# A change to a kernel

A Trainium2 kernel in raw Bass. Each change is traced through the code before it is run; then its result is given, and at the end why.

## The inputs

From the reference program:

~~~python
D_MODEL = 1024
BATCH = 1
SEQ = 256
DEPTH = 1
PLE_DIM = 256
EPS = 1e-6
GDN_HEADS = 8
GDN_DK = 128
GDN_DV = 128
GDN_CONV = 4
GDN_CHUNK = 64
GDN_QK = GDN_HEADS * GDN_DK
GDN_V = GDN_HEADS * GDN_DV
FOX_HEADS = 16
FOX_HD = 64
FOX_W = FOX_HEADS * FOX_HD
FOX_QBLOCK = 128
N_EXPERTS = 64
TOP_K = 8
D_EXPERT = 256
D_SHARED = 256
ROUTED_SCALE = 2.5
MOE_TOKEN_BLOCK = 128
IN_SPLITS = (2 * GDN_QK + GDN_V, GDN_V, GDN_HEADS, GDN_HEADS, 3 * FOX_W, FOX_HEADS, 2 * D_MODEL)
D_IN = 2 * GDN_QK + 2 * GDN_V + 2 * GDN_HEADS + 3 * FOX_W + FOX_HEADS + 2 * D_MODEL
kernel_name = 'hybrid_gdn_fox_moe_block'
_drawn_inputs = setup_inputs
def setup_inputs(seed: int = 0) -> dict:
    key = jax.random.key(seed)
    ks = jax.random.split(key, 32)
    f32 = jnp.float32
    L = DEPTH
    def nrm(k, shape, fan_in):
        return jax.random.normal(k, shape, f32) * (fan_in ** -0.5)
    def gain(k, shape):
        return 1.0 + 0.05 * jax.random.normal(k, shape, f32)
    dt = jnp.exp(jax.random.uniform(ks[5], (L, GDN_HEADS), f32, math.log(1e-3), math.log(0.1)))
    return {
        'x': jax.random.normal(ks[0], (BATCH, SEQ, D_MODEL), f32),
        'p': jax.random.normal(ks[1], (DEPTH, BATCH, SEQ, PLE_DIM), f32),
        'norm_mix': gain(ks[2], (L, D_MODEL)),
        'w_in': nrm(ks[3], (L, D_MODEL, D_IN), D_MODEL),
        'conv_w': nrm(ks[4], (L, GDN_CONV, 2 * GDN_QK + GDN_V), GDN_CONV),
        'a_log': jnp.log(jax.random.uniform(ks[6], (L, GDN_HEADS), f32, 1.0, 16.0)),
        'dt_bias': dt + jnp.log(-jnp.expm1(-dt)),
        'gdn_norm': gain(ks[7], (L, GDN_DV)),
        'fox_f_bias': 3.0 + 0.5 * jax.random.normal(ks[8], (L, FOX_HEADS), f32),
        'q_norm': gain(ks[9], (L, FOX_HD)),
        'k_norm': gain(ks[10], (L, FOX_HD)),
        'w_branch_gdn': nrm(ks[11], (L, GDN_V, D_MODEL), GDN_V),
        'w_branch_fox': nrm(ks[12], (L, FOX_W, D_MODEL), FOX_W),
        'w_out': nrm(ks[13], (L, D_MODEL, D_MODEL), D_MODEL),
        'norm_ffn': gain(ks[14], (L, D_MODEL)),
        'w_router': nrm(ks[15], (L, D_MODEL, N_EXPERTS), D_MODEL),
        'router_bias': 0.01 * jax.random.normal(ks[16], (L, N_EXPERTS), f32),
        'we_gate': nrm(ks[17], (L, N_EXPERTS, D_MODEL, D_EXPERT), D_MODEL),
        'we_up': nrm(ks[18], (L, N_EXPERTS, D_MODEL, D_EXPERT), D_MODEL),
        'we_down': nrm(ks[19], (L, N_EXPERTS, D_EXPERT, D_MODEL), D_EXPERT),
        'ws_gate': nrm(ks[20], (L, D_MODEL, D_SHARED), D_MODEL),
        'ws_up': nrm(ks[21], (L, D_MODEL, D_SHARED), D_MODEL),
        'ws_down': nrm(ks[22], (L, D_SHARED, D_MODEL), D_SHARED),
        'w_ple': nrm(ks[23], (L, PLE_DIM, D_MODEL), PLE_DIM),
        'ple_norm': gain(ks[24], (L, D_MODEL)),
        'ple_gate_norm': gain(ks[25], (L, D_MODEL)),
        'w_ple_gate': nrm(ks[26], (L, D_MODEL, D_MODEL), D_MODEL),
    }
def setup_inputs(seed=0):
    import zlib
    import numpy as np
    out = dict(_drawn_inputs(seed))
    spreads = {}
    factors = {'ple_norm': 3.012, 'ple_gate_norm': 7.603}
    for name, (base, spread) in spreads.items():
        noise = np.random.default_rng([zlib.crc32(name.encode()), seed]).standard_normal(out[name].shape)
        drawn = base * np.exp(spread * noise) if base else spread * noise
        out[name] = jnp.asarray(drawn.astype(out[name].dtype))
    for name, factor in factors.items():
        out[name] = (out[name] * factor).astype(out[name].dtype)
    return out
~~~

## The kernel

This version passes the check below. Parts that the changes do not touch are left out, as marked.

~~~python
from contextlib import ExitStack
import concourse.bass as bass
from concourse import mybir
P = 128
F32 = mybir.dt.float32
BF16 = mybir.dt.bfloat16
ALU = mybir.AluOpType
ACT = mybir.ActivationFunctionType
AX = mybir.AxisListType
S, D = 256, 1024
NT = S // P
KC = D // P
GH, DK = 8, 128
# ... lines 14 to 17 left out
BLK = 32
NB = P // BLK
MASKED = -1e30
C_QKV, C_Z, C_AB, C_FOX, C_F, C_MERGE = 0, 3072, 4096, 4112, 7184, 7200
WT = 512
A_SLOTS = 3
# ... lines 24 to 29 left out
TURNS = tuple(len(range(i, PAIRS, SLOTS)) for i in range(SLOTS))
R_CONV, R_NPG, R_GDN, R_QN, R_KN, R_ALL = 0, 96, 104, 105, 106, 107
R_NMIX = 112
def bc(ap, axis, n):
    v = ap.unsqueeze(axis)
    shape = list(v.shape)
    shape[axis] = n
# ... lines 37 to 47 stand in the diff
BESIDE_ATTENTION = (((M2_, 2), (M2_, 6)), ((M2_, 3), (M2_, 7)), ((M2_, 4), (YA_, 1)), ((YA_, 5), (YA_, 2)),
                    ((YA_, 6),), ((YA_, 3),), ((YA_, 7),), ((YA_, 4),))
OPENS = {1: "A", 5: "C", 6: "B", 4: "D"}
ALL_BANKS, PAIR_BANKS, HEAD_BANKS = tuple(range(8)), (0, 1, 2), (3, 4, 5, 6, 7)
LAST_BANKS = (1, 2, 3, 4, 5, 6, 7, 0)
def bank_fills():
    f = ["ncols", "xT.0.0", "xT.0.1", "xT.1.0", "xT.1.1"]
    f += ["qkv.0", "cols", "smallT", "qkv.1", "small", "qkv.2", "cum", "qkv.3", "gbT"]
    for c in range(4, 8):
        f += [f"qkv.{c}", f"gb.{c - 4}", TQ_BESIDE[c]]
# ... lines 58 to 66 stand in the diff
    for j in range(2):
        f += [f"o0.{j}", f"s1.{j}"]
    for j in range(2):
        f += [f"u1.{j}"]
# ... lines 71 to 77 stand in the diff
    g += [(f"s.{i}", HEAD_BANKS) for i in range(4)]
    for i in range(8):
        for p, k in BESIDE_ATTENTION[i]:
            if k in OPENS:
                g += [(f"{PAIRED[p]}.{OPENS[k]}", PAIR_BANKS)]
# ... lines 83 to 86 left out
    g += [(f"yf.{q}", PAIR_BANKS) for q in "ACBD"]
# ... lines 88 to 94 left out
    opened, turn, at = [0] * 8, {}, {}
# ... lines 96 to 99 left out
        at[name] = (b, opened[b])
        opened[b] += 1
    return at, opened
def program(nc, x, p, norm_mix, w_in, conv_w, a_log, dt_bias, gdn_norm, fox_f_bias, q_norm, k_norm,
# ... lines 104 to 106 left out
    with ctx:
# ... lines 108 to 111 left out
        bank = [ctx.enter_context(nc.psum_tensor(f"bank{i}", [P, 512], F32)) for i in range(8)]
# ... lines 113 to 139 left out
        def stats(n):
            lo = stat_used[0]
# ... lines 142 to 146 left out
        def at(lo, n):
            assert lo + n <= A_WORDS
            return arena[:, lo:lo + n]
        wring = [at(i * KC * WT, KC * WT).rearrange("p (c n) -> p c n", c=KC) for i in range(A_SLOTS)]
        R1 = A_SLOTS * KC * WT
        R2, RZ, RF = R1 + 6144, R1 + 12288, R1 + 14336
        TDT = RF + 6144
        TLT, TMT, TX, TV, TPB = (TDT + 2048 * i for i in range(1, 6))
        def prob(lo, n=16):
            return at(lo, n * P).rearrange("p (b t) -> p b t", b=n)
        qkvT = prob(R1, 48).rearrange("p (c n) t -> p c (n t)", n=NT)
        qk = at(R2, 4096).rearrange("p (n c) -> p n c", n=NT)
        vbeta = prob(R2 + 4096)
        zs = at(RZ, 2048).rearrange("p (n c) -> p n c", n=NT)
        fox = at(RF, 6144).rearrange("p (n c) -> p n c", n=NT)
        dT, lT, xi, vi = (prob(t) for t in (TDT, TLT, TX, TV))
# ... lines 163 to 165 left out
        NR = NB * 2 * GH
        lblk = at(TPB, BLK * BLK)[0:NR, :]
        xblk = at(TPB + BLK * BLK, BLK * BLK)[0:NR, :]
        vblk = at(TMT, BLK * BLK)[0:NR, :]
        rank1 = at(TMT + BLK * BLK, 256)[0:NR, :]
# ... lines 171 to 179 left out
        merge = at(R2, 4096).rearrange("p (n c) -> p n c", n=NT)
# ... lines 181 to 185 left out
        mix = at(R1 + 4096, 2048).rearrange("p (n c) -> p n c", n=NT)
        mixf = at(TDT, 2048).rearrange("p (n c) -> p n c", n=NT)
# ... lines 188 to 221 left out
        GBLOCKS = ((0, 0, 0, WT), (0, 1, WT, D), (1, 1, WT, D), (1, 0, 0, S), (1, 0, S, WT))
# ... lines 223 to 227 left out
        g1, g5 = (at(pair_at[1] + WT * i, WT) for i in range(2))
        def quarters(lo):
# ... lines 230 to 240 stand in the diff
        router_loaded = sem("router_loaded")
        first_loaded = sem("first_loaded")
        consts = sem("consts")
        zeroed = sem("zeroed")
        l_boxed, l_loaded = sem("l_boxed"), sem("l_loaded")
        solved, xv_boxed, xv_loaded = sem("solved"), sem("xv_boxed"), sem("xv_loaded")
# ... lines 247 to 257 left out
        geg = sem("geg")
        pick_made, gb_split, cf_split = sem("pick_made"), sem("gb_split"), sem("cf_split")
        bk_split = sem("bk_split")
        qkss, qkrinv = sem("qkss"), sem("qkrinv")
        d_ready, dexp_ready = sem("d_ready"), sem("dexp_ready")
        d_masked = sem("d_masked")
        scaled = sem("scaled")
        tq_copied = sem("tq_copied")
        oss, orinv, o_normed = sem("oss"), sem("orinv"), sem("o_normed")
        fss, frinv, f_normed = sem("fss"), sem("frinv"), sem("f_normed")
# ... lines 268 to 305 left out
        half_filled, kept, t_made, s_made = sem("half_filled"), sem("kept"), sem("t_made"), sem("s_made")
        ya_gated = sem("ya_gated")
        u_made, c11_made, activated = sem("u_made"), sem("c11_made"), sem("activated")
        place, opened = placed(bank_fills())
        def ps(name):
            return bank[place[name][0]]
        def wait_filled(eng, name):
            b, turn = place[name]
            eng.wait_ge(filled[b], turn + 1)
        def wait_drained(eng, name):
            b, turn = place[name]
# ... lines 317 to 338 stand in the diff
        rinv_x = [stats(NT) for _ in range(3)]
        dead_lo = stat_used[0]
# ... lines 341 to 343 left out
        beta = stats(16).rearrange("p (n c) -> p n c", n=NT)
        la = stats(48).rearrange("p (n c) -> p n c", n=NT)
        cs = stats(96)
        gb = stats(32)
        gtail = stats(16)
        eg_s = stats(16)
        et_s = stats(16)
        be_s = stats(16)
# ... lines 352 to 356 left out
        rq, rk = qk_ri[:, :, 0:GH], qk_ri[:, :, GH:2 * GH]
        gb_rest, cf_rest = t_s[:, 0, :], t_s[:, 1, :]
        rowsT = gbT[0:48, :].bitcast(BF16).rearrange("p (q t) -> p q t", q=2)
        gT3, bT3, cT3 = rowsT[:, 0, 0:P], rowsT[:, 0, P:S], rowsT[:, 1, :]
# ... lines 361 to 365 left out
        f_ss = sb("f_ss", [P, NT, 32])
# ... lines 367 to 378 left out
        def _(sp):
# ... lines 380 to 382 left out
            def load(t):
                src, c0, _ = wtiles[t]
                view = src.rearrange("(c q) n -> q c n", q=P)
                if t == 0:
                    sp.dma_start(wring[0][:, :, 0:S], view[:, :, c0:c0 + S]).then_inc(first_loaded, 16)
# ... lines 388 to 398 stand in the diff
                sp.dma_start(wring[t % A_SLOTS], view[:, :, c0:c0 + WT]).then_inc(w_loaded[t % A_SLOTS], 16)
            load(0)
# ... lines 401 to 403 left out
            for r, v in ((R_QN, q_norm), (R_KN, k_norm)):
                for half in range(2):
                    sp.dma_start(rv[r:r + 1, FD * half:FD * half + FD], v).then_inc(rows_loaded, 16)
            wv = w_in2.rearrange("(c q) n -> q c n", q=P)
# ... lines 408 to 416 left out
            def box_blocks():
                for j in range(4):
                    wait_drained(sp, f"bb.{j}")
                for r in range(NB):
                    v = lT[BLK * r:BLK * r + BLK, :, BLK * r:BLK * r + BLK]
                    sp.dma_start(lbox[r].rearrange("b k i -> k b i"), v).then_inc(l_boxed, 16)
                sp.wait_ge(l_boxed, 16 * NB)
                sp.dma_start(lblk, lbox.rearrange("r b k i -> (r b) (k i)")).then_inc(l_loaded, 16)
            def unbox_inverses():
# ... lines 426 to 432 stand in the diff
                        sp.dma_start(v[BLK * r:BLK * r + BLK, :, BLK * r:BLK * r + BLK], box[r].rearrange("b i j -> i b j")).then_inc(xv_loaded, 16)
# ... lines 434 to 440 stand in the diff
                wait_drained(sp, f"pv.{g}")
            sp.dma_start(p_t, p[0, 0].rearrange("(n q) c -> q n c", q=P)).then_inc(p_loaded, 16)
# ... lines 443 to 451 left out
            def load_last_up(s, pick):
                src = we_up[0, pick].rearrange("e (q c) f -> q e (c f)", c=KC)
                for i, done in enumerate((up_loaded[s], last_up_loaded)):
                    part = slice(EW // 2 * i, EW // 2 * (i + 1))
                    sp.dma_start(gu_in[s][:, 1, :, part], src[:, :, part]).then_inc(done, 16)
            def load_down(s, pick):
                sp.dma_start(d_in[s], we_down[0, pick].rearrange("e (q c) d -> q e (c d)", c=2)).then_inc(d_loaded[s], 16)
            def load_last_down(s, pick):
                src = we_down[0, pick].rearrange("e (q c) d -> q e (c d)", c=2)
                for i, done in enumerate((d_loaded[s], last_down_loaded)):
                    part = slice(EW // 2 * i, EW // 2 * (i + 1))
                    sp.dma_start(d_in[s][:, :, part], src[:, :, part]).then_inc(done, 16)
# ... lines 464 to 476 left out
            wait_drained(sp, "ya.D")
            sp.wait_ge(c11_made, YA_ + 1)
            load_gate_up(0, slice(0, 2))
            load(len(wtiles) - 1)
            wait_filled(sp, "yf.D")
            sp.dma_start(ngain, norm_ffn.to_broadcast([P, D])).then_inc(ngain_loaded, 16)
            load_gate(2, slice(4, 6))
            for n, j in BLOCKS:
                wait_drained(sp, f"mT.{n}.{j}")
            sp.dma_start(sgw, ws_gate[0].rearrange("(q c) f -> q c f", c=KC)).then_inc(sgw_loaded, 16)
            load_gate_up(1, slice(2, 4))
            sp.wait_ge(half_filled, 3 * WO_ + 3)
            sp.wait_ge(t_made, 4 * WO_ + 4)
            load_up(2, slice(4, 6))
            wait_filled(sp, "wo.B")
            load_down(2, slice(4, 6))
            def load_first_down(s, i, done):
                sp.dma_start(d_in[s][:, i:i + 1], we_down[0, 2 * s + i:2 * s + i + 1].rearrange("e (q c) d -> q e (c d)", c=2)).then_inc(done, 16)
# ... lines 495 to 535 left out
        def _(pool):
            g = nc.gpsimd
            steps = [0]
            def seq(ins):
                steps[0] += 1
                ins.then_inc(pool_step, 1)
                pool.wait_ge(pool_step, steps[0])
# ... lines 543 to 568 left out
            for k in range(3):
                ins = select(pick[:, :], pick[:, :], ALU.not_equal, 1.0, -16 * k, [[-1, 16]], 1)
# ... lines 571 to 577 stand in the diff
            g.memset(xblk[:, 0:BLK * BLK:BLK + 1], 1.0).then_inc(zeroed, 1)
            for i, (j, n) in enumerate(TQ_ORDER):
                pool.wait_ge(qkss, i + 1)
                v = qk_ri[:, n, 4 * j:4 * j + 4]
                seq(g.tensor_scalar(v, qk_ss[:, n, 4 * j:4 * j + 4], 1.0, EPS, ALU.mult, ALU.add))
                ins = g.tensor_tensor(v, v, nhalf[:, 0:4], ALU.pow)
                if j < 2:
# ... lines 585 to 590 stand in the diff
                g.tensor_tensor(f_ri[:, n, :], f_ri[:, n, :], nhalf[:, :], ALU.pow).then_inc(frinv, 1)
            pool.wait_ge(oss, 1)
            pool.wait_ge(qkrinv, 8)
# ... lines 594 to 607 left out
        def _(act):
            a = nc.scalar
            steps = [0]
            def seq(ins):
                steps[0] += 1
                ins.then_inc(act_step, 1)
                act.wait_ge(act_step, steps[0])
            def squares(k, src, junk, ready=None):
                for n in range(NT):
# ... lines 617 to 620 left out
                    a.activation(junk[:, n, :], src[:, n, :], ACT.Square, accum_out=ss_x[k][:, n:n + 1]).then_inc(sumsq, 1)
            def drain(name, dst, func=ACT.Copy, cols_used=512, **kw):
                wait_filled(act, name)
                a.activation(dst, ps(name)[:, 0:cols_used] if len(dst.shape) == 2 else
                             ps(name)[:, 0:cols_used].rearrange("p (a b) -> p a b", a=dst.shape[1]), func, **kw).then_inc(drained[place[name][0]], 1)
# ... lines 626 to 633 left out
            drain("smallT", narrowT, cols_used=S)
# ... lines 635 to 637 left out
            a.activation(beta, u_s[:, :, 8:16], ACT.Exp, scale=-1.0).then_inc(soft, 1)
            a.activation(nega[:, :], nega[:, :], ACT.Exp).then_inc(soft, 1)
            def turned(i):
                j, n = TQ_ORDER[i]
                nm = f"tq.{n}.{j}"
                if n == 1 or j > 1:
                    wait_filled(act, nm)
                    a.activation(qk[:, n, WT * j:WT * j + WT], ps(nm)[:, :], ACT.Copy).then_inc(tq_copied, 1)
                if i > 3:
                    act.wait_ge(qkss, i - 3)
                drain(nm, sq[i % 4], ACT.Square)
            for c in range(12):
# ... lines 650 to 654 left out
                if c == 8:
                    act.wait_ge(gstat, 1)
                    a.activation(eg_s, gb[:, 0:16], ACT.Exp).then_inc(geg, 1)
                    a.activation(et_s, gtail, ACT.Exp).then_inc(geg, 1)
# ... lines 659 to 667 stand in the diff
                    rows_ = slice(q + lo, q + lo + BLK)
                    ins = a.activation(dst(rows_, q), ps(name)[rows_, :].rearrange("p (b t) -> p b t", b=2 * GH), ACT.Copy, scale=scale)
                ins.then_inc(drained[place[name][0]], 1)
            def keep(p, i):
                act.wait_ge(half_filled, 3 * p + i + 1)
                a.activation((m1, m5)[i][p], ps(f"{PAIRED[p]}.{'AC'[i]}")[:, :], ACT.Copy).then_inc(kept, 1)
            def activate(p, func, n, j):
                name, v = PAIRED[p], result(p, n, j)
                if (n, j) == (0, 0):
                    drain(f"{name}.A", v, func)
                    return
                if n * j:
                    act.wait_ge(c11_made, p + 1)
# ... lines 681 to 686 stand in the diff
            halves("V5", lambda rows_, q: vi[rows_, :, q + BLK:q + 2 * BLK], 0, -1.0)
            keep(Z_, 1)
            for j in range(2):
                hi = slice(2 * BLK, P)
                wait_filled(act, f"P6.{j}")
                a.activation(p6[hi, GH * j:GH * j + GH, :], ps(f"P6.{j}")[hi, :].rearrange("p (b t) -> p b t", b=GH), ACT.Copy).then_inc(drained[place[f"P6.{j}"][0]], 1)
            activate(Z_, ACT.Silu, 0, 0)
            for j in range(2):
                lo = slice(0, 2 * BLK)
                wait_filled(act, f"V6.{j}")
                a.activation(vi[lo, GH * j:GH * j + GH, 2 * BLK:P], ps(f"V6.{j}")[lo, :].rearrange("p (b t) -> p b t", b=GH), ACT.Copy, scale=-1.0).then_inc(drained[place[f"V6.{j}"][0]], 1)
            activate(Z_, ACT.Silu, 0, 1)
            for j in range(2):
                hs = slice(4 * j, 4 * j + 4)
                drain(f"tg.{j}", qgT[:, hs, :])
                drain(f"wT.{j}", wTn[:, hs, :], scale=-1.0)
                drain(f"u0.{j}", u0[:, hs, :])
            for n, j in BLOCKS[2:]:
                activate(Z_, ACT.Silu, n, j)
            for j in range(2):
                drain(f"o0.{j}", oa[:, 0, WT * j:WT * j + WT])
                drain(f"s1.{j}", s1[:, 4 * j:4 * j + 4, :])
            for j in range(2):
                drain(f"u1.{j}", u1[:, 4 * j:4 * j + 4, :])
            for j in range(2):
                drain(f"o1.{j}", oa[:, 1, WT * j:WT * j + WT])
# ... lines 713 to 716 left out
            def head_columns(n):
                for j in range(4):
                    r = R_QN if j < 2 else R_KN
                    drain(f"fT.{n}.{j}", foxT[:, 4 * j:4 * j + 4, n * P:n * P + P], scale=cols[:, r:r + 1])
# ... lines 721 to 858 left out
        def _(pe):
# ... lines 860 to 865 left out
            def close(ins, name):
                ins.then_inc(filled[place[name][0]], 1)
# ... lines 868 to 883 left out
            def weights(k):
                pe.wait_ge(w_loaded[k % A_SLOTS], 16 * (k // A_SLOTS + 1))
                return wring[k % A_SLOTS]
            def half_product(o, lhs, rhs, fresh, chunks=range(HC)):
                for c in chunks:
                    ins = t.matmul(o[:, :], lhs[:, c, :], rhs[:, c, :], start=fresh and c == 0, stop=c == HC - 1, skip_group_check=not fresh)
                return ins
            def product(p, k):
                name, l = PAIRED[p], LEFT[p]
# ... lines 893 to 899 stand in the diff
                    pe.wait_ge(t_made, 4 * p + 1)
                    half_product(open_bank(f"{name}.C"), tok[l][0], wdif[p], True).then_inc(half_filled, 1)
                if k == 2:
                    pe.wait_ge(kept, 2 * p + 1)
                    close(half_product(ps(f"{name}.A"), a01, b10, False), f"{name}.A")
                if k == 6:
                    pe.wait_ge(s_made, 4 * l + 3)
                    pe.wait_ge(t_made, 4 * p + 3)
                    half_product(open_bank(f"{name}.B"), tok[l][2], b00, True).then_inc(half_filled, 1)
# ... lines 909 to 915 stand in the diff
                    pe.wait_ge(u_made, p + 1)
                    close(half_product(ps(f"{name}.B"), tok[l][1], b01, False), f"{name}.B")
                if k == 4:
                    pe.wait_ge(t_made, 4 * p + 4)
                    close(half_product(open_bank(f"{name}.D"), a11, wdif[p], True), f"{name}.D")
            pe.wait_ge(consts, 1)
            pe.wait_ge(nmix_loaded, 16)
            transposes("ncols", [nrows], 8)
            for _ in range(16):
# ... lines 925 to 929 left out
            def convolved(name):
                n, j = (int(i) for i in name.split(".")[1:])
# ... lines 932 to 954 left out
            def beside(name):
                kind = name.split(".")[0]
                if kind == "tq":
                    convolved(name)
                elif kind == "bb":
                    spread_rows(name)
                elif kind == "bbT":
                    pe.wait_ge(bk_split, 1)
                    part_transposes("bbT", [gb3[:, 1]])
                else:
                    key_products(name)
# ... lines 966 to 972 left out
            for c2 in range(12):
# ... lines 974 to 1000 left out
                if c2 == 2:
# ... lines 1002 to 1004 left out
                    for k, m in enumerate((tri, ones)):
                        for n in range(NT):
                            lo = 48 * k + 24 * n
                            ins = t.matmul(o[:, lo:lo + 24], m[:, :], la[:, n, :], start=True, stop=True)
# ... lines 1009 to 1012 left out
                if 4 <= c2 < 8:
                    spread_rows(f"gb.{c2 - 4}")
                if c2 > 3:
# ... lines 1016 to 1027 stand in the diff
                o = open_bank(name)
                for b in range(2 * GH):
                    for q in range(2):
                        l, out = lhs(b, 2 * BLK * q)
                        ins = t.matmul(o[out:out + BLK, b * BLK:b * BLK + BLK], l, rhs(b, 2 * BLK * q), start=True, stop=True)
                close(ins, name)
            def corner64(name, lhs, rhs, out):
                o = open_bank(name)
                j = int(name.split(".")[1])
# ... lines 1037 to 1058 left out
            pe.wait_ge(scaled, 3)
# ... lines 1060 to 1127 left out
            def fillers(g):
                for p, k in BESIDE_ATTENTION[g]:
                    if (p, k) == (YA_, 1):
                        for n in range(NT):
                            for j in range(2):
                                wait_drained(pe, f"oT.{n}.{j}")
# ... lines 1134 to 1140 stand in the diff
            for g in range(8):
                if g < 7:
# ... lines 1143 to 1148 left out
                elif g == 6:
# ... lines 1150 to 1165 left out
            half_product(ps("yf.A"), a00, halves_of(YF_)[0], True, (2, 3)).then_inc(half_filled, 1)
# ... lines 1167 to 1442 left out
        def _(dve):
# ... lines 1444 to 1449 left out
            def seq(ins):
                dve.wait_ge(dve_step, step(ins))
            def close(ins, name):
                ins.then_inc(drained[place[name][0]], 1)
            def blocks4(name, n=4):
                return ps(name)[:, 0:n * P].rearrange("p (a b) -> p a b", a=n)
# ... lines 1456 to 1462 left out
            for n, j in ((0, 0), (1, 0), (0, 1)):
                nm = f"xT.{n}.{j}"
# ... lines 1465 to 1470 left out
            def split(q, done):
                g2, r2 = gb[:, 16 * q:16 * q + 16], gb_rest[:, 16 * q:16 * q + 16]
                seq(v.tensor_copy(gb3[:, q, 0, :], g2))
                seq(v.tensor_tensor(r2, g2, gb3[:, q, 0, :], ALU.subtract))
                seq(v.tensor_copy(gb3[:, q, 1, :], r2))
                v.tensor_tensor(gb3[:, q, 2, :], r2, gb3[:, q, 1, :], ALU.subtract).then_inc(done, 1)
# ... lines 1477 to 1482 left out
            for c2 in range(12):
                nm = f"qkv.{c2}"
                wait_filled(dve, nm)
                for s in range(4):
                    for i in range(2):
                        ct = 2 * c2 + i
                        wcol = cols[:, R_CONV + 24 * (3 - s) + ct:R_CONV + 24 * (3 - s) + ct + 1]
                        src = ps(nm)[:, i * S:i * S + S - s]
                        dst = qkvT[:, ct, s:S]
# ... lines 1492 to 1531 left out
                if c2 == 3:
# ... lines 1533 to 1538 left out
                    v.tensor_tensor(cf3[:, :, 2, :], c2_, cf3[:, :, 1, :], ALU.subtract).then_inc(cf_split, 1)
                if 5 <= c2 < 9:
                    j = c2 - 5
                    nm = f"gb.{j}"
                    wait_filled(dve, nm)
                    d4 = dT[:, 4 * j:4 * j + 4, :]
                    close(v.tensor_tensor(d4, blocks4(nm), bc(gb[:, 4 * j:4 * j + 4], 2, P), ALU.subtract), nm)
                    wait_drained(dve, nm)
                    v.tensor_scalar(d4, d4, 0.0, None, ALU.min).then_inc(d_ready, 1)
                if c2 == 9:
                    dve.wait_ge(consts, 6)
                    for j in range(4):
                        dve.wait_ge(dexp_ready, j + 1)
                        d4 = dT[:, 4 * j:4 * j + 4, :]
                        v.tensor_tensor(d4, d4, bc(tri[:, :], 1, 4), ALU.mult).then_inc(d_masked, 1)
                if c2 == 10:
                    for j in range(4):
                        dve.wait_ge(d_masked, j + 1)
                        v.tensor_tensor(lT[:, 4 * j:4 * j + 4, :], dT[:, 4 * j:4 * j + 4, :], bc(stri[:, :], 1, 4), ALU.mult).then_inc(d_masked, 1)
                if c2 > 3:
                    square_sum(c2 - 4)
            def values(j):
                for n in range(NT):
                    nm = f"tq.{n}.{4 + j}"
                    wait_filled(dve, nm)
                    close(v.tensor_tensor(vbeta[:, GH * n + 4 * j:GH * n + 4 * j + 4, :], blocks4(nm), bc(beta[:, n, 4 * j:4 * j + 4], 2, P), ALU.mult), nm)
            def scaled_products(kind, dst, j):
                nm = f"{kind}.{j}"
                wait_filled(dve, nm)
                for i in range(4):
                    b = 4 * j + i
# ... lines 1570 to 1615 stand in the diff
                v.tensor_tensor(s1_, a10, a11, ALU.add).then_inc(s_made, 1)
                v.tensor_tensor(s3_, a00, a10, ALU.subtract).then_inc(s_made, 1)
                dve.wait_ge(s_made, 4 * l + 1)
                v.tensor_tensor(s2_, s1_, a00, ALU.subtract).then_inc(s_made, 1)
                dve.wait_ge(s_made, 4 * l + 3)
                v.tensor_tensor(s4_, a01, s2_, ALU.subtract).then_inc(s_made, 1)
            def weight_sum(p, k):
# ... lines 1623 to 1629 stand in the diff
                    dve.wait_ge(t_made, 4 * p + 1)
                    ins = v.tensor_tensor(b01, b11, b01, ALU.subtract)
                if k == 2:
                    dve.wait_ge(t_made, 4 * p + 1)
                    dve.wait_ge(half_filled, 3 * p + 1)
                    ins = v.tensor_tensor(b00, b11, wdif[p], ALU.subtract)
                if k == 4:
                    dve.wait_ge(t_made, 4 * p + 3)
                    dve.wait_ge(half_filled, 3 * p + 2)
                    ins = v.tensor_tensor(wdif[p], b10, b00, ALU.subtract)
                ins.then_inc(t_made, 1)
            def join(p, k):
                name = PAIRED[p]
                d01, d11, d10 = (result(p, n, j) for n, j in BLOCKS[1:])
                if k == 6:
                    dve.wait_ge(kept, 2 * p + 1)
                    dve.wait_ge(half_filled, 3 * p + 3)
                    v.tensor_tensor(d01, m1[p], ps(f"{name}.B")[:, :], ALU.add).then_inc(u_made, 1)
                if k == 3:
                    wait_filled(dve, f"{name}.C")
                    dve.wait_ge(u_made, p + 1)
                    close(v.tensor_tensor(d01, d01, ps(f"{name}.C")[:, :], ALU.add), f"{name}.C")
                if k == 7:
                    wait_filled(dve, f"{name}.B")
                    close(v.tensor_tensor(d10, m1[p], ps(f"{name}.B")[:, :], ALU.add), f"{name}.B")
                    dve.wait_ge(kept, 2 * p + 2)
                    wait_drained(dve, f"{name}.B")
                    v.tensor_tensor(d11, d10, m5[p], ALU.add).then_inc(c11_made, 1)
# ... lines 1658 to 1678 stand in the diff
            weight_sum(Z_, 4)
            for j in range(2):
                wait_filled(dve, f"P6.{j}")
            v.tensor_tensor(kbe, k1, bc(be_s[:, 8:16], 2, P), ALU.mult).then_inc(scaled, 1)
            def key_decays(*js):
                for j in js:
                    nm = f"cb.{j}"
                    wait_filled(dve, nm)
                    if j == 5:
                        for n in range(NT):
                            for half in range(2):
                                wait_filled(dve, f"oT.{n}.{half}")
                    src = ps(nm)[:, :].rearrange("p (f k) -> p f k", f=2)
                    dst = cbm[:, 2 * j:2 * j + 2, :]
# ... lines 1693 to 1695 left out
            for n in range(NT):
                dve.wait_ge(frinv, n + 1)
                src = fox[:, n, 0:2 * D].rearrange("p (a b) -> p a b", a=32)
                v.tensor_tensor(src, src, bc(f_ri[:, n, :], 2, FD), ALU.mult).then_inc(f_normed, 1)
# ... lines 1700 to 1741 left out
            def maxima(g):
                for f in (2 * g, 2 * g + 1):
                    nm = f"s.{f}"
# ... lines 1745 to 1831 left out
            def embedding(n, j):
                nm = f"e.{n}.{j}"
# ... lines 1834 to 1917 left out
            def place_tokens(e2):
                dst = onehot[:, :].rearrange("p (n e s) -> p n e s", n=NT, e=2)
# ... lines 1920 to 2015 left out
            def finish(r):
# ... lines 2017 to 2019 left out
                for n, j, turned in ((0, 1, 3), (1, 0, 2), (1, 1, 4)):
                    dve.wait_ge(hidT_filled, NT + turned)
                    src = bank[2 * n + j][:, :].rearrange("p (a b) -> p a b", a=4)
# ... lines 2023 to 2041 left out
                def gated_out(i):
                    n, _, lo, hi = GBLOCKS[i]
# ... lines 2044 to 2104 left out
~~~

## The check

Each version is built for the chip and then run in the instruction-level simulator with its race detector on. The run must end, and the outputs must be finite and agree with the reference within bounds. A version can fail by a data race, a semaphore race, a deadlock, NaN or inf, wrong values, a read of memory that it has not written, or a refusal by the build. The simulator fills memory that was never written with NaN and refuses most reads of bytes that still belong to an earlier tile.

## Change 1, to the kernel above

~~~diff
--- before.py
+++ after.py
@@ -37,11 +37,13 @@
     return v.to_broadcast(shape)
 TQ_ORDER = ((0, 0), (0, 1), (1, 0), (1, 1), (2, 0), (2, 1), (3, 0), (3, 1))
 TQ_BESIDE = {4 + i: f"tq.{n}.{j}" for i, (j, n) in enumerate(TQ_ORDER)}
-BESIDE_FOX = {(0, 0): ["tq.0.5", "tq.1.5", "kk.0", "kk.1"], (0, 1): ["bbT", "kk.2", "kk.3"],
-              (1, 0): ["bb.0", "bb.1", "bb.2", "bb.3"], (1, 1): ["qk.0", "qk.1"], (2, 0): ["qk.2", "qk.3"]}
-PAIRED = ("z", "m0", "m2", "ya", "yf", "wo")
-Z_, M0_, M2_, YA_, YF_, WO_ = range(6)
-LEFT = (0, 0, 0, 1, 2, 3)
+FOX_BANKS, SIDE_BANKS = (0, 1, 2), (3, 4, 5, 6, 7)
+FOX_ORDER = (("f0", 1, ["tq.0.5", "tq.1.5", "kk.0", "kk.1"]), ("f0", 2, []), ("f0", 5, ["bbT", "kk.2", "kk.3"]), ("f0", 6, []),
+             ("f0", 3, ["bb.0", "bb.1", "bb.2", "bb.3"]), ("f0", 7, ["qk.0", "qk.1"]), ("f0", 4, []),
+             ("f2", 1, ["qk.2", "qk.3"]), ("f2", 5, []), ("f2", 2, []), ("f2", 6, []), ("f2", 3, []), ("f2", 7, []), ("f2", 4, []))
+PAIRED = ("f0", "f2", "z", "m0", "m2", "ya", "yf", "wo")
+F0_, F2_, Z_, M0_, M2_, YA_, YF_, WO_ = range(8)
+LEFT = (0, 0, 0, 0, 0, 1, 2, 3)
 BLOCKS = ((0, 0), (0, 1), (1, 1), (1, 0))
 HC = KC // 2
 LO, HI = slice(0, HC), slice(HC, KC)
@@ -58,9 +60,12 @@
     for c in range(8, 12):
         f += [f"qkv.{c}", TQ_BESIDE[c]]
     f += ["tq.0.4", "tq.1.4"]
-    for j in range(6):
-        for n in range(NT):
-            f += [f"fox.{j}.{n}"] + BESIDE_FOX.get((j, n), [])
+    g = [(name, ALL_BANKS) for name in f]
+    for name, k, beside in FOX_ORDER:
+        if k in OPENS:
+            g += [(f"{name}.{OPENS[k]}", FOX_BANKS)]
+        g += [(b, SIDE_BANKS) for b in beside]
+    f = [f"fox.{j}.{n}" for j in (4, 5) for n in range(NT)]
     f += ["cT", "P5", "z.A", "X5", "V5", "z.C", "P6.0", "P6.1", "V6.0", "V6.1", "z.B", "z.D"]
     for j in range(2):
         f += [f"tg.{j}", f"wT.{j}", f"u0.{j}"]
@@ -71,7 +76,7 @@
     for j in range(2):
         f += [f"o1.{j}"]
     f += ["m0.A", "cb.0", "m0.C", "cb.1", "cb.2", "m0.B", "cb.3", "cb.4", "m0.D"]
-    g = [(name, ALL_BANKS) for name in f]
+    g += [(name, ALL_BANKS) for name in f]
     g += [(f"fT.0.{j}", HEAD_BANKS) for j in range(4)] + [("m2.A", PAIR_BANKS)]
     g += [(f"fT.1.{j}", HEAD_BANKS) for j in range(4)] + [(f"oT.{n}.{j}", HEAD_BANKS) for n in range(NT) for j in range(2)]
     g += [(name, HEAD_BANKS) for name in ("cb.5", "cb.6", "cb.7")] + [("m2.C", PAIR_BANKS)]
@@ -230,11 +235,11 @@
             return [at(lo + HC * P * i, HC * P).rearrange("p (c t) -> p c t", c=HC) for i in range(4)]
         left = [actT, oT, ofT, mixT]
         tok = [quarters(lo) for lo in (R1 + 4096, RZ, R1, R2 + 4096)]
-        wdif = [at(lo, HC * WT).rearrange("p (c n) -> p c n", c=HC) for lo in (R1, R1, TV, TPB, R1 + 2048)]
+        wdif = [at(lo, HC * WT).rearrange("p (c n) -> p c n", c=HC) for lo in (RZ, TX, R1, R1, TV, TPB, R1 + 2048)]
         wdif.append(spare.rearrange("p (c n) -> p c n", c=HC))
         holes = (RF + 1536, RF + 3840)
-        m1 = [at(lo, WT) for lo in (R1 + 2048, R1 + 3072, holes[0], holes[0], R2 + 4096, TDT)]
-        m5 = [at(lo, WT) for lo in (R1 + 2560, R1 + 3584, holes[1], holes[1], R2 + 4608, TDT + WT)]
+        m1 = [at(lo, WT) for lo in (TMT + 2 * P, RZ, R1 + 2048, R1 + 3072, holes[0], holes[0], R2 + 4096, TDT)]
+        m5 = [at(lo, WT) for lo in (TMT + 2 * P + WT, RZ + WT, R1 + 2560, R1 + 3584, holes[1], holes[1], R2 + 4608, TDT + WT)]
         x_loaded = [sem(f"x_loaded{n}") for n in range(NT)]
         rows_loaded, nmix_loaded, bias_loaded, small_loaded = (sem(s) for s in ("rows_loaded", "nmix_loaded", "bias_loaded", "small_loaded"))
         w_loaded = [sem(f"w_loaded{i}") for i in range(A_SLOTS)]
@@ -317,22 +322,24 @@
             eng.wait_ge(drained[b], turn + 1)
         w_in2, = (w_in[0],)
         wtiles = [(w_in2, C_QKV + WT * t, f"qkv.{2 * t + 1}") for t in range(6)]
-        wtiles += [(w_in2, C_FOX + WT * j, f"fox.{j}.1") for j in range(6)]
+        wtiles += [(w_in2, C_FOX + WT * j, f"fox.{j}.1" if j > 3 else f"f{j // 2 * 2}") for j in range(6)]
         wtiles += [(w_in2, C_Z + WT * j, "z") for j in range(2)]
         wtiles += [(w_in2, C_MERGE + WT * j, f"m{j // 2 * 2}") for j in range(4)]
         wtiles += [(w_branch_gdn[0], WT * j, "ya") for j in range(2)]
         wtiles += [(w_branch_fox[0], WT * j, "yf") for j in range(2)]
         wtiles += [(w_out[0], WT * j, "wo") for j in range(2)]
-        W_QKV, W_FOX, W_PAIRED = 0, 6, 12
+        W_QKV, W_FOX, W_Z = 0, 6, 12
+        FIRST_TILE = tuple(W_FOX + 2 * p if p < Z_ else W_Z + 2 * (p - Z_) for p in range(len(PAIRED)))
+        PAIR_OF = {FIRST_TILE[p] + i: (p, i) for p in range(len(PAIRED)) for i in range(2)}
         def halves_of(p):
-            k = W_PAIRED + 2 * p
+            k = FIRST_TILE[p]
             b0, b1 = wring[k % A_SLOTS], wring[(k + 1) % A_SLOTS]
             return b0[:, LO, :], b1[:, LO, :], b0[:, HI, :], b1[:, HI, :]
         def token_blocks(l):
             a = left[l]
             return a[:, LO, 0:P], a[:, HI, 0:P], a[:, LO, P:S], a[:, HI, P:S]
         def result(p, n, j):
-            dst, lo = ((zs, 0), (merge, 0), (merge, D), (mix, 0), (mixf, 0))[p]
+            dst, lo = ((fox, 0), (fox, D), (zs, 0), (merge, 0), (merge, D), (mix, 0), (mixf, 0))[p]
             return dst[:, n, lo + WT * j:lo + WT * j + WT]
         block = ctx.enter_context(nc.Block())
         ss_x = [stats(NT) for _ in range(3)]
@@ -388,11 +395,11 @@
                     sp.dma_start(wring[0][:, :, S:WT], view[:, :, c0 + S:c0 + WT]).then_inc(w_loaded[0], 16)
                     return
                 q = t - A_SLOTS
-                if q >= W_PAIRED and (q - W_PAIRED) % 2 == 0:
-                    p = (q - W_PAIRED) // 2
+                p, second = PAIR_OF.get(q, (None, None))
+                if p is not None and not second:
                     sp.wait_ge(half_filled, 3 * p + 3)
                     sp.wait_ge(t_made, 4 * p + 4)
-                elif q >= W_PAIRED:
+                elif p is not None:
                     wait_filled(sp, f"{wtiles[q][2]}.B")
                 elif q >= 0:
                     wait_filled(sp, wtiles[q][2])
@@ -426,7 +433,7 @@
                 sp.wait_ge(solved, 1)
                 for box, v in ((xbox, xblk), (vbox, vblk)):
                     sp.dma_start(box.rearrange("r b i j -> (r b) (i j)"), v).then_inc(xv_boxed, 16)
-                sp.wait_ge(zeroed, 2)
+                sp.wait_ge(zeroed, 3)
                 sp.wait_ge(xv_boxed, 32)
                 for box, v in ((xbox, xi), (vbox, vi)):
                     for r in range(NB):
@@ -434,7 +441,7 @@
             for t in range(3, len(wtiles) - 1):
                 if t == W_FOX + 5:
                     box_blocks()
-                if t == W_PAIRED + 1:
+                if t == W_Z + 1:
                     unbox_inverses()
                 load(t)
             for g in range(8):
@@ -571,7 +578,6 @@
                 if k < 2:
                     seq(ins)
             ins.then_inc(pick_made, 1)
-            g.memset(xi[:, :, :], 0.0).then_inc(zeroed, 1)
             g.memset(vi[:, :, :], 0.0).then_inc(zeroed, 1)
             wait_filled(pool, "xT.1.1")
             seq(g.memset(xblk, 0.0))
@@ -585,6 +591,8 @@
                     seq(ins)
                     ins = g.tensor_scalar(v, v, DK ** -0.5, 0.0, ALU.mult, ALU.add)
                 ins.then_inc(qkrinv, 1)
+            wait_filled(pool, "f2.D")
+            g.memset(xi[:, :, :], 0.0).then_inc(zeroed, 1)
             for n in range(NT):
                 pool.wait_ge(fss, n + 1)
                 seq(g.tensor_scalar(f_ri[:, n, :], f_ss[:, n, :], 1.0 / FD, EPS, ALU.mult, ALU.add))
@@ -659,9 +667,6 @@
                     for j in range(4):
                         act.wait_ge(d_ready, j + 1)
                         a.activation(dT[:, 4 * j:4 * j + 4, :], dT[:, 4 * j:4 * j + 4, :], ACT.Exp).then_inc(dexp_ready, 1)
-            for j in range(6):
-                for n in range(NT):
-                    drain(f"fox.{j}.{n}", fox[:, n, WT * j:WT * j + WT])
             def halves(name, dst, lo, scale):
                 wait_filled(act, name)
                 for q in (0, 2 * BLK):
@@ -681,6 +686,16 @@
                 else:
                     wait_drained(act, f"{name}.{'C' if j else 'D'}")
                 a.activation(v, v, func).then_inc(activated, 1)
+            keep(F0_, 0)
+            drain("f0.A", result(F0_, 0, 0))
+            keep(F0_, 1)
+            wait_filled(act, "f0.D")
+            keep(F2_, 0)
+            keep(F2_, 1)
+            drain("f2.A", result(F2_, 0, 0))
+            for j in (4, 5):
+                for n in range(NT):
+                    drain(f"fox.{j}.{n}", fox[:, n, WT * j:WT * j + WT])
             halves("P5", lambda rows_, q: p5[rows_, :, :], BLK, 1.0)
             keep(Z_, 0)
             halves("X5", lambda rows_, q: xi[rows_, :, q:q + BLK], BLK, -1.0)
@@ -893,7 +908,7 @@
                 a00, a01, _, a11 = token_blocks(l)
                 b00, b01, b10, b11 = halves_of(p)
                 if k == 1:
-                    weights(W_PAIRED + 2 * p)
+                    weights(FIRST_TILE[p])
                     half_product(open_bank(f"{name}.A"), a00, b00, True).then_inc(half_filled, 1)
                 if k == 5:
                     pe.wait_ge(s_made, 4 * l + 1)
@@ -909,7 +924,7 @@
                 if k == 3:
                     pe.wait_ge(s_made, 4 * l + 4)
                     pe.wait_ge(kept, 2 * p + 2)
-                    weights(W_PAIRED + 2 * p + 1)
+                    weights(FIRST_TILE[p] + 1)
                     close(half_product(ps(f"{name}.C"), tok[l][3], b11, False), f"{name}.C")
                 if k == 7:
                     pe.wait_ge(t_made, 4 * p + 2)
@@ -1016,12 +1031,14 @@
                     convolved(TQ_BESIDE[c2])
             for n in range(NT):
                 convolved(f"tq.{n}.4")
-            for j in range(6):
+            for pair_name, k, names in FOX_ORDER:
+                product(PAIRED.index(pair_name), k)
+                for name in names:
+                    beside(name)
+            for j in (4, 5):
                 w = weights(W_FOX + j)
                 for n in range(NT):
                     project(f"fox.{j}.{n}", w, n)
-                    for name in BESIDE_FOX.get((j, n), []):
-                        beside(name)
             pe.wait_ge(cf_split, 1)
             part_transposes("cT", [cf3[:, n] for n in range(NT)])
             def corner32(name, lhs, rhs):
@@ -1134,7 +1151,7 @@
                     product(p, k)
             def first_chunks():
                 a00, _, _, _ = token_blocks(LEFT[YF_])
-                weights(W_PAIRED + 2 * YF_)
+                weights(FIRST_TILE[YF_])
                 half_product(open_bank("yf.A"), a00, halves_of(YF_)[0], True, (0, 1))
             products(0)
             products(1)
@@ -1570,46 +1587,6 @@
                     ins = v.scalar_tensor_tensor(out=dst[:, b, :], in0=ps(nm)[:, i * P:i * P + P], scalar=rk[:, b // GH, b % GH:b % GH + 1],
                                                  in1=dst[:, b, :], op0=ALU.mult, op1=ALU.mult)
                 close(ins, nm)
-            values(0)
-            dve.wait_ge(qkrinv, 8)
-            seq(v.tensor_tensor(gb[:, 16:32].rearrange("p (n c) -> p n c", n=NT), beta, rk, ALU.mult))
-            split(1, bk_split)
-            values(1)
-            dve.wait_ge(d_masked, 8)
-            scaled_products("kk", lT, 0)
-            scaled_products("kk", lT, 1)
-            wait_filled(dve, "bbT")
-            close(v.tensor_copy(bT3, ps("bbT")[0:48, 0:P // 2].bitcast(BF16)), "bbT")
-            scaled_products("kk", lT, 2)
-            scaled_products("kk", lT, 3)
-            for j in range(4):
-                nm = f"bb.{j}"
-                wait_filled(dve, nm)
-                wait_drained(dve, f"kk.{j}")
-                l4 = lT[:, 4 * j:4 * j + 4, :]
-                close(v.tensor_tensor(l4, l4, blocks4(nm), ALU.mult), nm)
-            for j in range(4):
-                scaled_products("qk", dT, j)
-            dve.wait_ge(geg, 2)
-            dve.wait_ge(tq_copied, 6)
-            seq(v.tensor_tensor(be_s, eg_s, gb[:, 16:32], ALU.mult))
-            et3 = et_s.rearrange("p (n c) -> p n c", n=NT)
-            seq(v.tensor_tensor(et3, et3, rk, ALU.mult))
-            q1 = qk[:, 1, 0:D].rearrange("p (h d) -> p h d", h=GH)
-            k0 = qk[:, 0, D:2 * D].rearrange("p (h d) -> p h d", h=GH)
-            k1 = qk[:, 1, D:2 * D].rearrange("p (h d) -> p h d", h=GH)
-            v.tensor_tensor(q1, q1, bc(eg_s[:, 8:16], 2, P), ALU.mult).then_inc(scaled, 1)
-            v.tensor_tensor(k0, k0, bc(et_s[:, 0:8], 2, P), ALU.mult).then_inc(scaled, 1)
-            dve.wait_ge(l_loaded, 16)
-            dve.wait_ge(zeroed, 3)
-            lb, xb = (q.rearrange("p (i j) -> p i j", i=BLK) for q in (lblk, xblk))
-            for k in range(BLK - 1):
-                m = BLK - 1 - k
-                outer = rank1[:, 0:m * (k + 1)].rearrange("p (i j) -> p i j", i=m)
-                seq(v.tensor_tensor(outer, bc(lb[:, k, k + 1:BLK], 2, k + 1), bc(xb[:, k, 0:k + 1], 1, m), ALU.mult))
-                below = xb[:, k + 1:BLK, 0:k + 1]
-                seq(v.tensor_tensor(below, below, outer, ALU.subtract))
-            v.tensor_copy(vblk.rearrange("p (j i) -> p j i", j=BLK), xblk.rearrange("p (i j) -> p j i", i=BLK)).then_inc(solved, 1)
             def token_sums(l):
                 a00, a01, a10, a11 = token_blocks(l)
                 s1_, s3_, s2_, s4_ = tok[l]
@@ -1623,7 +1600,7 @@
                 b00, b01, b10, b11 = halves_of(p)
                 if k == 1:
                     for i in range(2):
-                        tile = W_PAIRED + 2 * p + i
+                        tile = FIRST_TILE[p] + i
                         dve.wait_ge(w_loaded[tile % A_SLOTS], 16 * (tile // A_SLOTS + 1))
                     ins = v.tensor_tensor(wdif[p], b01, b00, ALU.subtract)
                 if k == 3:
@@ -1658,21 +1635,85 @@
                 if k == 4:
                     wait_filled(dve, f"{name}.D")
                     close(v.tensor_tensor(d10, d10, ps(f"{name}.D")[:, :], ALU.add), f"{name}.D")
-            token_sums(LEFT[Z_])
-            for n in range(NT):
-                for half in range(2):
-                    for j in range(2):
-                        wait_drained(dve, f"fox.{2 * half + j}.{n}")
-                    src = fox[:, n, D * half:D * half + D]
-                    seq(v.tensor_tensor(at(TPB, 1024), src, src, ALU.mult))
-                    ins = v.tensor_reduce(f_ss[:, n, 16 * half:16 * half + 16], at(TPB, 1024).rearrange("p (a b) -> p a b", a=16), AX.X, ALU.add)
-                    if half:
-                        ins.then_inc(fss, 1)
-                        dve.wait_ge(fss, n + 1)
-                    else:
-                        seq(ins)
+            values(0)
+            dve.wait_ge(qkss, 8)
+            weight_sum(F0_, 1)
+            values(1)
+            token_sums(LEFT[F0_])
+            dve.wait_ge(qkrinv, 8)
+            seq(v.tensor_tensor(gb[:, 16:32].rearrange("p (n c) -> p n c", n=NT), beta, rk, ALU.mult))
+            split(1, bk_split)
+            weight_sum(F0_, 2)
+            dve.wait_ge(d_masked, 8)
+            scaled_products("kk", lT, 0)
+            scaled_products("kk", lT, 1)
+            wait_filled(dve, "bbT")
+            close(v.tensor_copy(bT3, ps("bbT")[0:48, 0:P // 2].bitcast(BF16)), "bbT")
+            weight_sum(F0_, 4)
+            scaled_products("kk", lT, 2)
+            scaled_products("kk", lT, 3)
+            weight_sum(F0_, 3)
+            join(F0_, 6)
+            join(F0_, 3)
+            for j in range(4):
+                nm = f"bb.{j}"
+                wait_filled(dve, nm)
+                wait_drained(dve, f"kk.{j}")
+                l4 = lT[:, 4 * j:4 * j + 4, :]
+                close(v.tensor_tensor(l4, l4, blocks4(nm), ALU.mult), nm)
+            join(F0_, 7)
+            scaled_products("qk", dT, 0)
+            scaled_products("qk", dT, 1)
+            join(F0_, 4)
+            weight_sum(F2_, 1)
+            weight_sum(F2_, 2)
+            scaled_products("qk", dT, 2)
+            scaled_products("qk", dT, 3)
+            weight_sum(F2_, 4)
+            weight_sum(F2_, 3)
+            join(F2_, 6)
+            dve.wait_ge(l_loaded, 16)
+            dve.wait_ge(zeroed, 2)
+            lb, xb = (q.rearrange("p (i j) -> p i j", i=BLK) for q in (lblk, xblk))
+            JOINED = {9: 3, 16: 7, 22: 4}
+            for k in range(BLK - 1):
+                m = BLK - 1 - k
+                outer = rank1[:, 0:m * (k + 1)].rearrange("p (i j) -> p i j", i=m)
+                seq(v.tensor_tensor(outer, bc(lb[:, k, k + 1:BLK], 2, k + 1), bc(xb[:, k, 0:k + 1], 1, m), ALU.mult))
+                below = xb[:, k + 1:BLK, 0:k + 1]
+                seq(v.tensor_tensor(below, below, outer, ALU.subtract))
+                if k in JOINED:
+                    join(F2_, JOINED[k])
+            v.tensor_copy(vblk.rearrange("p (j i) -> p j i", j=BLK), xblk.rearrange("p (i j) -> p j i", i=BLK)).then_inc(solved, 1)
+            dve.wait_ge(geg, 2)
+            dve.wait_ge(tq_copied, 6)
+            seq(v.tensor_tensor(be_s, eg_s, gb[:, 16:32], ALU.mult))
+            et3 = et_s.rearrange("p (n c) -> p n c", n=NT)
+            seq(v.tensor_tensor(et3, et3, rk, ALU.mult))
+            q1 = qk[:, 1, 0:D].rearrange("p (h d) -> p h d", h=GH)
+            k0 = qk[:, 0, D:2 * D].rearrange("p (h d) -> p h d", h=GH)
+            k1 = qk[:, 1, D:2 * D].rearrange("p (h d) -> p h d", h=GH)
+            v.tensor_tensor(q1, q1, bc(eg_s[:, 8:16], 2, P), ALU.mult).then_inc(scaled, 1)
+            v.tensor_tensor(k0, k0, bc(et_s[:, 0:8], 2, P), ALU.mult).then_inc(scaled, 1)
+            for p in (F0_, F2_):
+                for q in "ACBD":
+                    wait_drained(dve, f"{PAIRED[p]}.{q}")
+            dve.wait_ge(c11_made, F2_ + 1)
+            def fox_squares(n, half):
+                src = fox[:, n, D * half:D * half + D]
+                seq(v.tensor_tensor(at(TPB, 1024), src, src, ALU.mult))
+                ins = v.tensor_reduce(f_ss[:, n, 16 * half:16 * half + 16], at(TPB, 1024).rearrange("p (a b) -> p a b", a=16), AX.X, ALU.add)
+                if half:
+                    ins.then_inc(fss, 1)
+                    dve.wait_ge(fss, n + 1)
+                else:
+                    seq(ins)
+            fox_squares(0, 0)
+            fox_squares(0, 1)
             weight_sum(Z_, 1)
             weight_sum(Z_, 3)
+            fox_squares(1, 0)
+            fox_squares(1, 1)
             wait_filled(dve, "cT")
             close(v.tensor_copy(rowsT[:, 1, :], ps("cT")[0:48, 0:P].bitcast(BF16)), "cT")
             weight_sum(Z_, 2)
~~~

### Trace

1. The diff in order:
 - The fox projection for columns 0..2047 becomes two paired products, "f0" and "f2". Their banks are FOX_BANKS 0,1,2, with side work on 3..7. Pair indices shift: F0_=0, F2_=1, Z_=2.
 - bank_fills: fox.0..3 become A/C/B/D fills; fox.4 and fox.5 stay.
 - wdif, m1, m5 gain two entries each: RZ, TX; TMT+256, RZ; TMT+768, RZ+512.
 - wtiles, FIRST_TILE, PAIR_OF and result() are renumbered.
 - SP load takes its waits through PAIR_OF; unbox_inverses waits zeroed 3; the W_Z trigger is renamed.
 - Pool: memset of xi moves after filled f2.D.
 - ACT: fox drains become keep and drain calls for F0_ and F2_, then fox.4/5.
 - PE: weights(FIRST_TILE[..]) and a FOX_ORDER loop.
 - DVE: the block of values, kk, bb, qk and solve is interleaved with weight_sum and join calls; fox_squares is split.

2. Tile numbers. FIRST_TILE[0]=6+0=6, [1]=8, [2]=12+2*0=12, and [7]=22. wtiles has 6+6+2+4+2+2+2=24 entries, so wo takes 22 and 23, matching. Tile 6 goes to slot 0 and tile 7 to slot 1. Both need w_loaded 16*(2+1)=48. Slot 0's first tile increments w_loaded[0] once (its first half uses first_loaded), so three loads give 48. Load(6) has q=3, not in PAIR_OF, and waits filled of qkv.7, which PE reaches before this phase. Tile 9 has q=6, giving (0, 0): SP waits half_filled 3 and t_made 4. Tile 10 has q=7 and waits filled f0.B.

3. Token sums. tok[0] is R1+4096..R1+6144, which is chunks 16..23 of qkvT, the value channels. Does DVE overwrite them before PE has transposed them? values(1) precedes token_sums and waits filled of tq.0.5 and tq.1.5; values(0) waits tq.0.4 and tq.1.4. Those are the value transposes, so the overwrite follows the reads.

4. RZ reuse. m1[F2_] is RZ and m5[F2_] is RZ+512, inside wdif[F0_]. ACT runs `wait_filled(act, "f0.D")` before keep(F2_, 0), and D is the last product that reads wdif[F0_]. The close is attached to the matmul, so its increment marks completion. Ordered.

5. TX reuse. wdif[F2_] is xi's memory. The memset now follows filled f2.D, the last reader. The zeroed order becomes vi 1, xblk 2, xi 3. DVE needs xblk (2) and SP needs xi (3); both counts agree with the new order.

6. TMT reuse. m1[F0_] and m5[F0_] cover TMT+256..TMT+1280, under vblk and rank1. Those are written by the solve on DVE, after join(F0_, 7) has read m5: weight_sum(F2_, 1) is issued behind that join, and weight_sum(F2_, 2) waits for its increment (t_made 5) ahead of the solve. The earlier tenants of TMT are in left-out lines.

7. Count t_made by hand. The only printed increment is the one at the end of weight_sum, `ins.then_inc(t_made, 1)`. The waits inside are: k=1 none; k=3 t_made 4p+1; k=2 t_made 4p+1 and half_filled 3p+1; k=4 `dve.wait_ge(t_made, 4 * p + 3)` and half_filled 3p+2. So k=4 requires three earlier increments of its pair, meaning k=1, k=3 and k=2 all issued before it.

8. The Z_ calls after the change are issued 1, 3, 2, 4. With p=2 and t_made 8 beforehand, the values are 9 (wdif), 10 (b01), 11 (b00), and k=4's wait for 11 is met. PE reads the same numbering: k=6 waits 4p+3 for b00, k=7 waits 4p+2 for b01.

9. The F0_ calls are issued as `weight_sum(F0_, 1)`, `weight_sum(F0_, 2)`, `weight_sum(F0_, 4)`, then `weight_sum(F0_, 3)`. With p=0: after k=1, t_made=1. k=2 waits for 1, which holds, and half_filled 1, which PE's k=1 matmul supplies; t_made=2. Then values, kk.0, kk.1 and bbT pass. At k=4 DVE waits for t_made >= 3, while the value is 2.

10. Can another party supply the third increment? The k=3 call is later in the same DVE program, after kk.2 and kk.3, so it is behind the blocked wait. All four branches of weight_sum are printed and each call increments once, after its own waits. p=0 leaves no earlier pair to contribute.

11. Does PE get far enough to matter? FOX_ORDER gives f0 k=1, four side fills, k=2 (after kept 1 from ACT), k=5 (s_made 1 and t_made 1, both present), then bbT, kk.2, kk.3, then k=6. k=5 raises half_filled to 2, so k=4's other wait is met. PE's k=6 waits for `t_made, 4 * p + 3` = 3 and stops as well. ACT passes keep(F0_, 1), then stops at f0.D, which PE never fills. SP load(9) waits half_filled 3 and t_made 4. Pool waits filled f2.D. Every queue ends waiting.

12. The same order 1, 2, 4, 3 is used for F2_, with the wait at 7 and only 6 available there; it would stop too.

13. Weighing: steps 3 to 6 show the memory overlays they examine ordered on the printed lines, apart from TMT's unseen earlier tenants. The t_made wait of step 9 cannot be satisfied on any schedule, since its missing increment sits behind it on the same in-order queue. The forecast is a deadlock at DVE's weight_sum(F0_, 4), with t_made stuck at 2.

Verdict before the run: it deadlocks (chance of passing: 4 in 100).

### Result

The version deadlocked.

~~~text
DeadlockException: Deadlock detected!
simulate(): machine quiescent with 10 timeline(s) still parked — deadlock:
  Core 0: DVE waits for an instruction of its own.
  The program has branches, so an instruction said to be still to come may never run.
  Core 0: DVE is stuck at I-4967 (EventSemaphore, just before kernel.py:1616): t_made (Sem246) is 2 and must be >= 3. DVE I-4968 (TensorTensor, kernel.py:1616) would add 1, but comes 1 instruction after this wait, on the same engine; 29 more instructions would add to it.
  Core 0: ACT is stuck at I-675 (EventSemaphore, just before kernel.py:678): filled0 (Sem118) is 6 and must be >= 7. PE I-1632 (Matmult, kernel.py:904) would add 1, but comes 47 instructions after I-1571, where PE is stuck; 12 more instructions would add to it.
  Core 0: PE is stuck at I-1571 (EventSemaphore, just before kernel.py:904): t_made (Sem246) is 2 and must be >= 3. DVE I-4968 (TensorTensor, kernel.py:1616) would add 1, but comes 1 instruction after I-4967, where DVE is stuck; 29 more instructions would add to it.
  Core 0: PL is stuck at I-532 (Memset, kernel.py:595): filled1 (Sem119) is 5 and must be >= 8. PE I-1582 (Matmult, kernel.py:904) would add 1, but comes 9 instructions
~~~

## Trying a fix

Steps 9 and 11 found this: DVE waits at `weight_sum(F0_, 4)` for t_made 3 with 2 posted, and PE's f0 k=6 waits for the same 3. Step 12 names the F2_ twin. Both pairs need the order 1, 3, 2, 4, which PE's thresholds also assume.

~~~diff
--- before.py
+++ after.py
@@ -1644,4 +1644,5 @@
             seq(v.tensor_tensor(gb[:, 16:32].rearrange("p (n c) -> p n c", n=NT), beta, rk, ALU.mult))
             split(1, bk_split)
+            weight_sum(F0_, 3)
             weight_sum(F0_, 2)
             dve.wait_ge(d_masked, 8)
@@ -1653,5 +1654,4 @@
             scaled_products("kk", lT, 2)
             scaled_products("kk", lT, 3)
-            weight_sum(F0_, 3)
             join(F0_, 6)
             join(F0_, 3)
@@ -1667,9 +1667,9 @@
             join(F0_, 4)
             weight_sum(F2_, 1)
+            weight_sum(F2_, 3)
             weight_sum(F2_, 2)
             scaled_products("qk", dT, 2)
             scaled_products("qk", dT, 3)
             weight_sum(F2_, 4)
-            weight_sum(F2_, 3)
             join(F2_, 6)
             dve.wait_ge(l_loaded, 16)
~~~

Each pair now counts wdif, b01, b00, wdif as 4p+1 to 4p+4, so the waits of DVE, PE and SP match their data. No increment is added or lost, and k=3 needs only k=1 and the loaded tiles. The remaining risk is a fault hidden behind the deadlock, most likely an earlier tenant of TMT, TX or RF in left-out lines. The printed waits otherwise trace through, so passing is likely. Chance of passing: 82 in 100.

The patched version passed the check.

The run confirms that the order 1, 3, 2, 4 in both new pairs ends the deadlock, and the check found no other fault behind it; the patched version was not run on a chip. That both pairs need this order is stricter than the printed waits: 1, 2, 3, 4 would meet them too, since PE runs k=6, which waits for all three sums, before k=7. What k=4 needs is k=3 before it. It cures the fault and keeps the paired products. What it gives up is the placement of k=3 after the kk work for F0_ and after qk.2 and qk.3 for F2_: it now stands before k=2 in both. The F2_ move was not tested alone.

## Why change 1 failed

The deciding rule is in the code: `t_made` is one counter, so a wait names a number of finished sums, not a particular sum. `weight_sum` for `k == 4` waits `4 * p + 3`, which fits only an order in which three sums of the pair come before it.

Before the change these lines were protected by the calls themselves: `Z_`, the one pair whose calls are printed in full, sums in the order 1, 3, 2, 4.

A chip would hang as well: the wait is unsatisfiable by the program's own order, and the Trainium skill page on debugging hangs lists unsatisfiable semaphore waits as a cause.

The trace in hindsight. The forecast was right. Step 9 decided it, and step 10 excluded any other source of the third increment.

One false detail, in step 9: "Then values, kk.0, kk.1 and bbT pass". `values(0)` precedes k=1 and `values(1)` stands between k=1 and k=2; after k=2 come only the `d_masked` wait, kk.0, kk.1 and bbT. The count of 2 is unaffected. Step 7's "k=1 none" holds for `t_made` only: k=1 also waits on `w_loaded` for both of its tiles, which does not change the count either.

Step 12's count of 6 against 7 for F2_ is right but was never reached in the failing run; the patched version makes the third sum of F2_ before k=4, so the wait for 7 is met. Step 6 left TMT's earlier tenants open because those lines are left out. The patched version keeps that placement and passed with the race detector on, so the check found no fault in it.

To carry over. When a change reorders calls that share one counting semaphore, recompute for every wait which call its number now stands for: a number too high can block the queue on its own later increment, and one too low lets a reader go before its data.
